# A change to a kernel

A Trainium2 kernel in Tile for eight cores. Each change is traced through the code before it is run; then its result is given, and at the end why.

## The inputs

From the reference program:

~~~python
D_MODEL = 1024
BATCH = 1
SEQ = 512
DEPTH = 1
HEAD_DIM = 64
N_HEADS = D_MODEL // HEAD_DIM
SB_HEADS = N_HEADS // 4
SWA_HEADS = N_HEADS // 2
SWA_KV_HEADS = SWA_HEADS // 4
MOBA_HEADS = N_HEADS - SB_HEADS - SWA_HEADS
SB_W = SB_HEADS * HEAD_DIM
SWA_W = SWA_HEADS * HEAD_DIM
SWA_KV_W = SWA_KV_HEADS * HEAD_DIM
MOBA_W = MOBA_HEADS * HEAD_DIM
MIX_W = SB_W + SWA_W + MOBA_W
IN_W = 3 * SB_W + SWA_W + 2 * SWA_KV_W + 3 * MOBA_W
Q_BLOCK = 128
WINDOW = 128
MOBA_BLOCK = 256
MOBA_TOPK = 3
NUM_BUCKETS = 32
MAX_DISTANCE = 128
BIAS_HEADS = SWA_HEADS + MOBA_HEADS
N_EXPERTS = 32
TOP_K = 4
D_FF = D_MODEL
SWIGLU_LIMIT = 7.0
SWIGLU_ALPHA = 1.702
MOE_BLOCK = 256
EPS = 1e-6
NEG = -1e30
kernel_name = "hymba_style_sb_swa_moba_moe_trunk"
_drawn_inputs = setup_float32
def setup_float32(seed: int = 0) -> dict:
    key = jax.random.key(0)
    ks = jax.random.split(key, 20)
    f32 = jnp.float32
    nrm = lambda k, shape, s: jax.random.normal(k, shape, f32) * s
    return {
        "x": nrm(ks[0], (BATCH, SEQ, D_MODEL), 1.0),
        "c": nrm(ks[1], (BATCH, D_MODEL), 1.0),
        "w_in": nrm(ks[2], (DEPTH, D_MODEL, IN_W), D_MODEL ** -0.5),
        "w_out": nrm(ks[3], (DEPTH, MIX_W, D_MODEL), MIX_W ** -0.5),
        "g_norm_mix": 1.0 + nrm(ks[4], (DEPTH, D_MODEL), 0.1),
        "g_norm_ffn": 1.0 + nrm(ks[5], (DEPTH, D_MODEL), 0.1),
        "g_group": 1.0 + nrm(ks[6], (DEPTH, MIX_W), 0.1),
        "w_mod": nrm(ks[7], (DEPTH, D_MODEL, 6 * D_MODEL), 0.5 * D_MODEL ** -0.5),
        "b_mod": nrm(ks[8], (DEPTH, 6 * D_MODEL), 0.02),
        "swa_sinks": nrm(ks[9], (DEPTH, SWA_HEADS), 1.0),
        "rel_bias": nrm(ks[10], (NUM_BUCKETS, BIAS_HEADS), 0.5),
        "w_router": nrm(ks[11], (DEPTH, D_MODEL, N_EXPERTS), D_MODEL ** -0.5),
        "b_router": nrm(ks[12], (DEPTH, N_EXPERTS), 0.01),
        "w_gate_up": nrm(ks[13], (DEPTH, N_EXPERTS, D_MODEL, 2 * D_FF), D_MODEL ** -0.5),
        "b_gate_up": nrm(ks[14], (DEPTH, N_EXPERTS, 2 * D_FF), 0.02),
        "w_down": nrm(ks[15], (DEPTH, N_EXPERTS, D_FF, D_MODEL), D_FF ** -0.5),
        "b_down": nrm(ks[16], (DEPTH, N_EXPERTS, D_MODEL), 0.02),
        "g_final": 1.0 + nrm(ks[17], (D_MODEL,), 0.1),
    }
def setup_float32(seed=0):
    import zlib
    import numpy as np
    out = dict(_drawn_inputs(seed))
    spreads = {}
    factors = {'swa_sinks': 4.415, 'b_router': 5.638, 'b_gate_up': 8.0, 'b_down': 8.0}
    for name, (base, spread) in spreads.items():
        noise = np.random.default_rng([zlib.crc32(name.encode()), seed]).standard_normal(out[name].shape)
        drawn = base * np.exp(spread * noise) if base else spread * noise
        out[name] = __import__('jax').numpy.asarray(drawn.astype(out[name].dtype))
    for name, factor in factors.items():
        out[name] = (out[name] * factor).astype(out[name].dtype)
    return out
def setup_inputs():
    return {k: jnp.asarray(v).astype(jnp.bfloat16) for k, v in setup_float32(0).items()}
~~~

## The kernel

This version passes the check below. Parts that the changes do not touch are left out, as marked.

~~~python
import math
import ml_dtypes
import numpy as np
import concourse.bass as bass
from concourse import mybir
from concourse.kernels.custom_comms.mesh import (
    tile_mesh_allgather_device,
    tile_mesh_alltoall_device,
)
BF = mybir.dt.bfloat16
F32 = mybir.dt.float32
I32 = mybir.dt.int32
AF = mybir.ActivationFunctionType
ALU = mybir.AluOpType
AX = mybir.AxisListType
C3 = ("core_a", "core_b", "hbm")
GROUPS = [list(range(8))]
NEGV = -1e30
EPS = 1e-6
P = 128
CAP = 96
JCAP = 72
N0 = 11
N1 = 5
def input_shard_spec():
    return {
        "c": (None, C3),
        "w_mod": (None, C3, None),
        "w_out": (None, None, "hbm"),
        "g_norm_ffn": (None, "hbm"),
        "g_final": ("hbm",),
        "swa_sinks": (None, C3),
    }
def _bucket(n):
    n = np.maximum(n, 0)
    nf = np.maximum(n, 1).astype(np.float32)
    large = 16 + (np.log(nf / np.float32(16)) / np.float32(math.log(8.0)) * np.float32(16)).astype(np.int32)
    return np.where(n < 16, n, np.minimum(large, 31))
# ... lines 39 to 55 left out
def kernel(tc, ins, outs):
# ... lines 57 to 63 left out
    csel = nc.inline_tensor(np.stack([np.tile(np.array([1.0 - (r % 2), r % 2, r, -(r % 2)]), (P, 1)) for r in range(8)]).astype(np.float32), name="csel")
    cbias = nc.inline_tensor(_bias_select().astype(bf), name="cbias")
    cov = nc.inline_tensor(np.concatenate([np.arange(32)[:, None], np.zeros((32, 2)), np.eye(32), np.tile(CAP + JCAP * np.arange(6), (32, 1)), np.tile(8 * np.arange(4), (32, 1))], 1).astype(np.float32), name="cov")
    scr = nc.dram_tensor("bias_scratch", [1, 1152], BF)
    def dep(a, b):
        tc.add_manual_dep(a.ins, b.ins.name, mybir.DependencyInfo(mybir.DependencyClass.Sync, mybir.DependencyReason.DATA), reason="dma throttle")
    def rsq(dst, src):
        nc.gpsimd.tensor_scalar(out=dst, in0=src, scalar1=EPS, scalar2=None, op0=ALU.add)
        nc.gpsimd.tensor_tensor(out=dst, in0=dst, in1=mhalf[:] if len(dst.shape) == 2 else mhalf[:].unsqueeze(2).to_broadcast([P, 4, 2]), op=ALU.pow)
# ... lines 73 to 76 left out
    def wload(dst, src, after=None):
# ... lines 78 to 93 left out
    with es:
        cst = es.enter_context(tc.sbuf_pool(name="cst", bufs=1))
        w01 = es.enter_context(tc.sbuf_pool(name="w01", bufs=2))
        cm = cst.tile([P, 5 * P], BF, name="cm")
        ident, anti, ntri, stri, iota = [cm[:, i * P:(i + 1) * P] for i in range(5)]
        cones = cst.tile([P, 2 * P + 2], BF, name="cones")
# ... lines 100 to 105 left out
        wz = cst.tile([P, 512], BF, name="wz")
        nc.gpsimd.memset(wz[:], 0.0)
        def warm(dst, n, lhs=None, rhs=None, after=None):
            for _ in range(n):
                w_ = tc.keep_in_program_order(nc.tensor.matmul(dst, lhsT=wz[:, 0:P] if lhs is None else lhs, rhs=wz[:] if rhs is None else rhs, start=True, stop=True))
                if after is not None:
                    dep(w_, after)
                    after = None
        hsel = cst.tile([P, 4], F32, name="hsel")
        x2 = cst.tile([P, 512], F32, name="x2")
        gfin = cst.tile([P, 512], BF, name="gfin")
        modT = cst.tile([P, 48], F32, name="modT")
        rb = cst.tile([P, 32], F32, name="rb")
        bT = cst.tile([P, 96], F32, name="bT")
        covt = cst.tile([32, 45], F32, name="covt")
        u_all = cst.tile([P, 8, 512], BF, name="u_all")
        r_all = cst.tile([P, 8, 34], F32, name="r_all")
        halfm = cst.tile([P, 16], F32, name="halfm")
# ... lines 124 to 126 left out
        def release(n, after=None):
            for _ in range(min(n, len(pend))):
                wload(*pend.pop(0), after)
                after = None
        def load_expert(idx, pool, halves=False, lazy=False):
# ... lines 132 to 136 left out
            for hf in range(2):
                for which in range(2):
                    w = pool.tile([P, 8, 512], BF, name=f"gu{hf}{which}")
# ... lines 140 to 142 left out
            for hf in range(2):
                w = pool.tile([P, 8, 512], BF, name=f"dn{hf}")
# ... lines 145 to 154 left out
        with tc.sbuf_pool(name="att", bufs=1) as at, tc.psum_pool(name="psA", bufs=1) as ps, contextlib.ExitStack() as es3, contextlib.ExitStack() as es2:
            def bank(tag, dt=F32):
                return ps.tile([P, 512 if dt == F32 else 1024], dt, name=tag, bufs={"z": 2, "s": 4, "t": 2}[tag])
            er = es2.enter_context(tc.sbuf_pool(name="early", bufs=1))
            ct = er.tile([P, 1], BF, name="ct")
            nc.sync.dma_start(out=ct[:], in_=ins["c"][0].rearrange("(p o) -> p o", o=1))
            wmod = er.tile([P, 6144], BF, name="wmod")
            nc.sync.dma_start(out=wmod[:, 0:2048], in_=ins["w_mod"][0][:, 0:2048])
            vec = er.tile([60, P], BF, name="vec")
# ... lines 164 to 166 left out
            xt = er.tile([P, 4, 1024], BF, name="xt")
# ... lines 168 to 170 left out
            win = er.tile([P, 8, 576], BF, name="win")
            wv = ins["w_in"][0].rearrange("(k p) f -> p k f", p=P)
            starts = [hd * 64 + 256, hd * 64 + 1792, hd * 64, hd * 64 + 1536, pid * 64 + 768, par * 64 + 1280, hd * 64 + 512, par * 64 + 1408, hd * 64 + 2048]
            tcol = at.tile([33, 2], BF, name="tcol")
            nc.vector.memset(tcol[:], 1.0)
            cb = er.tile([33, 1152], BF, name="cb")
# ... lines 177 to 183 left out
            cact = at.tile([P, 1], BF, name="cact")
            nc.scalar.activation(cact[:], ct[:], AF.Silu)
            tc.keep_in_program_order(nc.scalar.preload_act_table_set("natural_log_exp_and_others"))
            vecT = at.tile([P, 60], F32, name="vecT")
            bmodT = vecT[:, 0:48]
            def mod_mine(c0, c1, tag, keep=False):
                n = c1 - c0
                pm = bank("t")
                for j in range(n):
                    m_ = nc.tensor.matmul(pm[:, j:j + 1], lhsT=wmod[:, (c0 + j) * P:(c0 + j + 1) * P], rhs=cact[:], start=True, stop=True)
                    if keep and j == 0:
                        tc.keep_in_program_order(m_)
                mine = at.tile([P, n], F32, name=f"mine{tag}")
                cp = nc.vector.tensor_copy(mine[:], pm[:, 0:n])
                allm = at.tile([P, 8, n], F32, name=f"allm{tag}")
                tile_mesh_allgather_device(tc, allm[:], mine[:], "R p f -> S p R f", replica_groups=GROUPS)
                return cp, allm
# ... lines 201 to 207 left out
            A1 = at.tile([P, 8], F32, name="A1")
            a1i = nc.vector.scalar_tensor_tensor(out=A1[:], in0=modT[:, 8:16], scalar=1.0, in1=vecT[:, 48:56], op0=ALU.add, op1=ALU.mult)
            ssq = at.tile([P, 4], F32, name="ssq")
            xn = er.tile([P, 4, 1024], BF, name="xn")
            xres = at.tile([P, 512], BF, name="xres")
            rstd = at.tile([P, 4], F32, name="rstd")
            epsb = cst.tile([P, 1], F32, name="epsb")
            nc.vector.memset(epsb[:], EPS)
            mhalf = cst.tile([P, 4], F32, name="mhalf")
            nc.vector.memset(mhalf[:], -0.5)
            hT = er.tile([P, 8, 512], BF, name="hT")
# ... lines 219 to 239 left out
            vrow = er.tile([1, 1152], BF, name="vrow")
# ... lines 241 to 244 left out
            ggrow = er.tile([16, 64], BF, name="ggrow")
            nc.sync.dma_start(out=ggrow[:], in_=ins["g_group"][0].rearrange("(a b) -> a b", b=64))
            nc.sync.dma_start(out=hsel[:], in_=csel[bass.ds(pid, 1)].rearrange("a p t -> (a p) t"))
            gfrow = at.tile([1, 512], BF, name="gfrow")
            nc.sync.dma_start(out=gfrow[:], in_=ins["g_final"][:].unsqueeze(0))
            nmsb = at.tile([P, 768], BF, name="nmsb")
            kq = er.tile([P, 768], F32, name="kq")
# ... lines 252 to 254 left out
            sinkc = at.tile([P, 1], BF, name="sinkc")
            nc.sync.dma_start(out=sinkc[:], in_=ins["swa_sinks"][0:1, 0:1].to_broadcast([P, 1]))
            tc.keep_in_program_order(nc.sync.dma_start(out=scr[:, :], in_=vrow[:]))
            bsw = at.tile([P, 256], BF, name="bsw")
            bmb = at.tile([P, 768], BF, name="bmb")
            scf = scr[:, :]
            def hankel(off, step, n):
                return bass.AP(tensor=scf.tensor, offset=off, ap=[[step, P], [1, n]])
            wo = at.tile([P, 8, 512], BF, name="wo")
# ... lines 264 to 267 left out
            wr = at.tile([P, 8, 32], BF, name="wr")
            small.append((wr[:], ins["w_router"][0].rearrange("(k p) e -> p k e", p=P)))
            brb = at.tile([P, 32], BF, name="brb")
            small.append((brb[:], ins["b_router"][0:1, :].to_broadcast([P, 32])))
            bgu = at.tile([96, P], BF, name="bgu")
# ... lines 273 to 286 left out
            recv = at.tile([P, 8, P], BF, name="recv")
            qs = at.tile([P, 256], BF, name="qs")
            kk = at.tile([P, 512], BF, name="kk")
            qw = at.tile([64, 512], BF, name="qw")
            kw = at.tile([64, 512], BF, name="kw")
            v = at.tile([P, 4, 192], BF, name="v")
            def projT(c0, rhs, n):
                pp = bank("s")
                for o in range(0, n, 256):
                    for k in range(8):
                        nc.tensor.matmul(pp[:, o:o + 256], lhsT=win[:, k, c0:c0 + P], rhs=rhs(k, o), start=k == 0, stop=k == 7)
                return pp
# ... lines 299 to 307 left out
            sinkc32 = at.tile([P, 1], F32, name="sinkc32")
            tc.keep_in_program_order(nc.gpsimd.tensor_copy(sinkc32[:], sinkc[:]))
            for w_ in (4, 2, 1):
                nc.gpsimd.tensor_tensor(out=allb[:, 0:w_], in0=allb[:, 0:w_], in1=allb[:, w_:2 * w_], op=ALU.add)
            nc.gpsimd.tensor_tensor(out=modT[:, 16:48], in0=allb[:, 0], in1=bmodT[:, 16:48], op=ALU.add)
            half = at.tile([P, 32], F32, name="half")
            nc.gpsimd.tensor_scalar(out=half[:], in0=modT[:, 16:48], scalar1=hsel[:, 0:1], scalar2=None, op0=ALU.mult)
            half2 = at.tile([P, 32], F32, name="half2")
            nc.gpsimd.tensor_scalar(out=half2[:], in0=modT[:, 16:48], scalar1=hsel[:, 1:2], scalar2=None, op0=ALU.mult)
            hv, hv2 = [a[:].rearrange("p (q h k) -> p q h k", h=2, k=4) for a in (half, half2)]
            nc.gpsimd.tensor_tensor(out=halfm[:].rearrange("p (q k) -> p q k", k=4), in0=hv[:, :, 0], in1=hv2[:, :, 1], op=ALU.add)
            A2h = at.tile([P, 4], F32, name="A2h")
            nc.gpsimd.tensor_scalar(out=A2h[:], in0=sc2h, scalar1=1.0, scalar2=None, op0=ALU.add)
            nc.gpsimd.tensor_tensor(out=A2h[:], in0=A2h[:], in1=vecT[:, 56:60], op=ALU.mult)
            dgs = []
            for n_, col in enumerate((gt1h, A2h[:])):
                dg = at.tile([P, 4, P], BF, name=f"dg{n_}")
                for k in range(4):
                    nc.gpsimd.tensor_scalar(out=dg[:, k, :], in0=ident, scalar1=col[:, k:k + 1], scalar2=None, op0=ALU.mult)
                dgs.append(dg)
            shb = at.tile([P, 8], BF, name="shb")
            nc.gpsimd.tensor_copy(shb[:], modT[:, 24:32])
            for t in range(4):
                pvv = bank("t")
                for k in range(8):
                    nc.tensor.matmul(pvv[:, 0:192], lhsT=hT[:, k, t * P:(t + 1) * P], rhs=win[:, k, 384:576], start=k == 0, stop=k == 7)
                if t % 2 == 0:
                    nc.scalar.copy(v[:, t, :], pvv[:, 0:192])
                else:
                    v_i = nc.vector.tensor_copy(v[:, t, :], pvv[:, 0:192])
            pv = bank("t", BF)
            tc.keep_in_program_order(nc.tensor.transpose(pv[0:64, 0:16], ggrow[:], ident[0:16, 0:16]))
            ggT = at.tile([P, 8], F32, name="ggT")
            nc.vector.tensor_copy(ggT[0:64, 0:4], pv[0:64, 0:4])
# ... lines 342 to 344 left out
            zreg = [za[:, 0:256], za[:, 256:512], zb[:, 0:128], zb[:, 128:256]]
            tc.keep_in_program_order(nc.tensor.matmul(za[:, :], lhsT=ident, rhs=nmsb[:, 0:512], start=True, stop=False, skip_group_check=True))
            tc.keep_in_program_order(nc.tensor.matmul(zb[:, 0:256], lhsT=ident, rhs=nmsb[:, 512:768], start=True, stop=False, skip_group_check=True))
            for kb in range(4):
                q = qs[0:64, 0:256] if kb < 2 else qs[0:64, 128:256]
# ... lines 350 to 358 left out
            for i in range(4):
                c0 = 128 if i == 0 else 0
                nc.tensor.matmul(swr[i], lhsT=anti, rhs=bsw[:, c0:256], start=True, stop=False, skip_group_check=True)
                nc.tensor.matmul(swr[i], lhsT=qw[:, i * P:(i + 1) * P], rhs=kw[:, (i - 1) * P + c0:(i + 1) * P], start=False, stop=True, skip_group_check=True)
            es2.close()
            w2 = es4.enter_context(tc.sbuf_pool(name="w2", bufs=1, side="right", reuse_waits="tile"))
            lt = es3.enter_context(tc.sbuf_pool(name="late", bufs=1))
            ea = lt.tile([P, 768], F32, name="ea")
            sp = lt.tile([P, 768], BF, name="sp")
            nmx = lt.tile([P, 8], F32, name="nmx")
            mx = lt.tile([P, 4], F32, name="mx")
            sm = lt.tile([P, 8], F32, name="sm")
            es_ = lt.tile([P, 4], F32, name="es_")
# ... lines 372 to 375 left out
            pm = lt.tile([P, 768], BF, name="pm")
# ... lines 377 to 380 left out
            for tt, n, o in ((0, 256, 0), (1, 512, 256)):
                nc.scalar.activation(pm[:, o:o + n], mbs[tt][:, 0:n], AF.Exp, bias=nmx[:, tt:tt + 1], accum_out=sm[:, tt:tt + 1])
            nc.vector.tensor_reduce(out=mx[:, 0:1], in_=swr[0], axis=AX.X, op=ALU.max)
            nc.vector.tensor_reduce(out=mx[:, 1:2], in_=swr[1], axis=AX.X, op=ALU.max)
            nc.vector.tensor_reduce(out=mx[:, 2:4], in_=sw23[:, :].rearrange("p (a b) -> p a b", a=2), axis=AX.X, op=ALU.max)
            nc.vector.tensor_scalar(out=nmx[:, 2:6], in0=mx[:], scalar1=sinkc32[:], scalar2=-1.0, op0=ALU.max, op1=ALU.mult)
            pw = lt.tile([P, 4, 256], BF, name="pw")
            for i in range(4):
                c0 = 128 if i == 0 else 0
                nc.scalar.activation(pw[:, i, c0:256], swr[i], AF.Exp, bias=nmx[:, 2 + i:3 + i], accum_out=sm[:, 2 + i:3 + i])
            nc.scalar.activation(es_[:], nmx[:, 2:6], AF.Exp, bias=sinkc32[:])
            nc.vector.reciprocal(sm[:, 0:2], sm[:, 0:2])
# ... lines 393 to 395 left out
            for kb in range(4):
                nc.tensor.matmul(zreg[kb], lhsT=ntri, rhs=spr[kb], start=False, stop=False, skip_group_check=True)
                for k2 in range(kb + 1, 4):
                    dst = zreg[kb]
                    if kb < 2 and k2 >= 2:
                        dst = zreg[kb][:, 128:256]
                    nc.tensor.matmul(dst, lhsT=nones, rhs=spr[k2], start=False, stop=k2 == 3, skip_group_check=True)
            aT = lt.tile([P, 768], BF, name="aT")
            nc.scalar.activation(aT[:, 0:512], za[:, :], AF.Exp)
            nc.scalar.activation(aT[:, 512:768], zb[:, 0:256], AF.Exp)
            gt1b = lt.tile([P, 512], BF, name="gt1b")
            A2b = lt.tile([P, 512], F32, name="A2b")
            for dst, dg in zip((gt1b[:], A2b[:]), dgs):
                pb = bank("t")
                nc.tensor.matmul(pb[:, :], lhsT=ones, rhs=dg[:].rearrange("p a b -> p (a b)"), start=True, stop=True)
                nc.scalar.copy(dst, pb[:, :])
            nc.vector.tensor_tensor(out=sm[:, 2:6], in0=sm[:, 2:6], in1=es_[:], op=ALU.add)
            nc.vector.reciprocal(sm[:, 2:6], sm[:, 2:6])
# ... lines 414 to 416 left out
            pmT = lt.tile([P, 6, P], BF, name="pmT")
            tp = bank("t", BF)
            for b in range(6):
                nc.tensor.transpose(tp[:, b * P:(b + 1) * P], pm[:, b * P:(b + 1) * P], ident)
            nc.vector.tensor_copy(pmT[:].rearrange("p a b -> p (a b)"), tp[:, 0:768])
            pwT = lt.tile([P, 8, P], BF, name="pwT")
            tp = bank("t", BF)
            for b in range(1, 8):
                nc.tensor.transpose(tp[:, b * P:(b + 1) * P], pw[:, b // 2, (b % 2) * P:(b % 2 + 1) * P], ident)
            pwt_i = nc.scalar.copy(pwT[:, 1:4].rearrange("p a b -> p (a b)"), tp[:, 128:512])
            nc.vector.tensor_copy(pwT[:, 4:8].rearrange("p a b -> p (a b)"), tp[:, 512:1024])
            src = lt.tile([P, 8, P], BF, name="src")
            srcv = src[:].rearrange("p (t d) f -> p d t f", d=2)
            def to_src(dst, s):
                nc.vector.tensor_copy(dst[:, 0], s)
                nc.vector.tensor_copy(dst[:, 1], dst[:, 0])
            omb = bank("s")
            for tt, bs in ((0, (0, 1)), (1, (2, 3, 4, 5))):
                for n_, b in enumerate(bs):
                    nc.tensor.matmul(omb[0:64, tt * P:(tt + 1) * P], lhsT=v[:, n_, 128:192], rhs=pmT[:, b, :], start=n_ == 0, stop=n_ == len(bs) - 1, skip_group_check=True)
            to_src(srcv[0:64, :, :, 64:128], omb[0:64, 0:256].rearrange("p (t i) -> p t i", i=64))
            osb = bank("s")
# ... lines 439 to 453 left out
            rrow = lt.tile([1, 64], BF, name="rrow")
            nc.vector.tensor_copy(rrow[:, 0:32], pr[0:1, 0:32])
            nc.vector.tensor_tensor(out=rrow[:, 32:64], in0=pr[0:1, 0:32], in1=rrow[:, 0:32], op=ALU.subtract)
            pr = bank("t")
            for k in range(2):
# ... lines 459 to 461 left out
            nc.tensor.matmul(pb[:, :], lhsT=ones[0:1, :], rhs=gfrow[:], start=True, stop=True)
            nc.vector.tensor_copy(gfin[:], pb[:, :])
            pb = bank("t", BF)
            nc.tensor.transpose(pb[:, 0:96], bgu[:], ident[0:96, 0:96])
            nc.vector.tensor_copy(bT[:], pb[:, 0:96])
            bup = bT[:, 0:64].rearrange("p (e a) -> p e a", a=16)[:, :, 8:16]
            nc.gpsimd.tensor_scalar(out=bup, in0=bup, scalar1=1.0, scalar2=None, op0=ALU.add)
            for j in range(8):
                wsc = nc.scalar.activation(wo[:, j, :], wo[:, j, :], AF.Identity, scale=ggT[:, j:j + 1])
                dep(wsc, pwt_i)
            for j in range(4):
                wg_ = nc.vector.tensor_tensor(out=wo[:, 2 * j:2 * j + 2, :], in0=wo[:, 2 * j:2 * j + 2, :], in1=gt1b[:].unsqueeze(1).to_broadcast([P, 2, 512]), op=ALU.mult)
                dep(wg_, src_i)
            release(N1, src_i)
            tile_mesh_alltoall_device(tc, recv[:], src[:], replica_groups=GROUPS)
            sq = lt.tile([P, 4, 256], BF, name="pw")[:].rearrange("p a b -> p (a b)").rearrange("p (a b) -> p a b", b=P)
            mg = lt.tile([P, 8, P], BF, name="pwT")
            nc.scalar.activation(sq[64:128], recv[64:128], AF.Square)
            rv = recv[0:64].rearrange("p (j h) f -> p j h f", h=2)
            for g in range(2):
# ... lines 482 to 484 left out
            def lhs(a, g, j):
                return a[64:128, j, :] if g == 2 else a[0:64, 4 * g + j, :]
# ... lines 487 to 493 left out
            rs = lt.tile([P, 4], F32, name="rs")
# ... lines 495 to 498 left out
            for g in range(2):
                for j in range(4):
                    nc.tensor.matmul(pg_[g][:, :], lhsT=lhs(mg, g, j), rhs=wo[0:64, 4 * g + j, :], start=j == 0, stop=j == 3)
                    nc.tensor.matmul(pg_[2][:, :], lhsT=lhs(recv, 2, 4 * g + j), rhs=wo[64:128, 4 * g + j, :], start=j == 0 and g == 0, stop=j == 3 and g == 1)
            nc.vector.scalar_tensor_tensor(out=x2[:], in0=pg_[0][:, :], scalar=rs[:, 0:1], in1=xres[:], op0=ALU.mult, op1=ALU.add)
            nc.vector.scalar_tensor_tensor(out=x2[:], in0=pg_[1][:, :], scalar=rs[:, 1:2], in1=x2[:], op0=ALU.mult, op1=ALU.add)
            nc.vector.scalar_tensor_tensor(out=x2[:], in0=pg_[2][:, :], scalar=rs[:, 2:3], in1=x2[:], op0=ALU.mult, op1=ALU.add)
            pay = lt.tile([P, 512], BF, name="pay")
            payf = lt.tile([P, 34], F32, name="payf")
            uT = lt.tile([P, 768], BF, name="sp")
            ujunk = lt.tile([P, 768], BF, name="aT")
            nc.vector.tensor_tensor(out=pay[:, 0:512], in0=x2[:], in1=A2b[:], op=ALU.mult)
            tile_mesh_allgather_device(tc, u_all[:], pay[:], "R p f -> S p R f", replica_groups=GROUPS, stream="half0")
            nc.scalar.activation(ujunk[:, 0:512], x2[:], AF.Square, accum_out=payf[:, 32:33])
            nc.vector.memset(payf[:, 33:34], 0.0)
            tp = bank("t", BF)
            for k in range(4):
                nc.tensor.transpose(tp[:, k * P:(k + 1) * P], pay[:, k * P:(k + 1) * P], ident)
            nc.vector.tensor_copy(uT[:, 0:512], tp[:, 0:512])
            pl = bank("t")
# ... lines 519 to 522 left out
            gate = lt.tile([P, 1], F32, name="gate")
            gate_i = tc.keep_in_program_order(nc.gpsimd.memset(gate[:], 0.0))
            release(24, gate_i)
        moe = es.enter_context(tc.sbuf_pool(name="moe", bufs=1, reuse_waits="tile"))
        psm = es.enter_context(tc.psum_pool(name="psM", bufs=2))
        wt[2] = load_expert(pid * 4 + 2, w2)
        wt[3] = load_expert(pid * 4 + 3, w01)
        ufv = r_all[:].rearrange("p (t d) f -> p t d f", d=2)
        tiny = lambda n, name, dt=F32: moe.tile([P] + list(n), dt, name=name)
        lg = tiny([4, 34], "lg")
        nc.vector.tensor_tensor(out=lg[:], in0=ufv[:, :, 0, :], in1=ufv[:, :, 1, :], op=ALU.add)
        rst2 = tiny([4], "rst2")
        nc.scalar.activation(rst2[:], lg[:, :, 32], AF.Ln, bias=epsb[:], scale=1.0 / 1024)
        nc.scalar.activation(rst2[:], rst2[:], AF.Exp, scale=-0.5)
        L = tiny([4, 32], "L")
        nc.vector.tensor_tensor(out=L[:], in0=lg[:, :, 0:32], in1=rst2[:].unsqueeze(2).to_broadcast([P, 4, 32]), op=ALU.mult)
        nc.vector.tensor_tensor(out=L[:], in0=L[:], in1=rb[:].unsqueeze(1).to_broadcast([P, 4, 32]), op=ALU.add)
        m8 = tiny([4, 8], "m8")
        for t in range(4):
            nc.vector.max(out=m8[:, t, :], in_=L[:, t, :])
        mk = tiny([1, 4, 32], "mk", BF)
        nc.vector.tensor_tensor(out=mk[:, 0], in0=L[:], in1=m8[:, :, 3:4].to_broadcast([P, 4, 32]), op=ALU.is_ge)
        warm(psm.tile([P, 512], F32, name="gu", bufs=4)[:, :], 9, rhs=u_all[:, 7, :])
        pp = psm.tile([P, 512], F32, name="g")
        nc.tensor.matmul(pp[:, 0:128], lhsT=stri, rhs=mk[:, 0].rearrange("p a b -> p (a b)"), start=True, stop=False, skip_group_check=True)
        for t in range(3):
            nc.tensor.matmul(pp[:, (t + 1) * 32:128], lhsT=ones, rhs=mk[:, 0, t:t + 1, :].to_broadcast([P, 3 - t, 32]), start=False, stop=t == 2, skip_group_check=True)
        posp = tiny([4, 32], "posp")
        nc.vector.scalar_tensor_tensor(out=posp[:], in0=pp[:, 0:128].rearrange("p (a b) -> p a b", a=4), scalar=1.0, in1=mk[:, 0], op0=ALU.add, op1=ALU.mult)
        poso = tiny([4, 4], "poso")
        nc.vector.tensor_scalar(out=poso[:], in0=posp[:, :, bass.ds(pid * 4, 4)], scalar1=-1.0, scalar2=None, op0=ALU.add)
        ex = tiny([4, 40], "ex")
        nc.vector.tensor_tensor(out=ex[:, :, 0:32], in0=L[:], in1=m8[:, :, 0:1].to_broadcast([P, 4, 32]), op=ALU.subtract)
        nc.vector.tensor_tensor(out=ex[:, :, 32:40], in0=m8[:], in1=m8[:, :, 0:1].to_broadcast([P, 4, 8]), op=ALU.subtract)
        nc.scalar.activation(ex[:], ex[:], AF.Exp)
        tc.keep_in_program_order(nc.scalar.preload_act_table_set("sigmoid_and_others"))
        wsum = tiny([4], "wsum")
        nc.vector.tensor_reduce(out=wsum[:], in_=ex[:, :, 32:36], axis=AX.X, op=ALU.add)
        nc.vector.reciprocal(wsum[:], wsum[:])
        wts = tiny([4, 32], "wts")
        nc.vector.tensor_tensor(out=wts[:], in0=ex[:, :, 0:32], in1=wsum[:].unsqueeze(2).to_broadcast([P, 4, 32]), op=ALU.mult)
        wtso = tiny([4, 4], "wtso")
        nc.vector.tensor_copy(wtso[:], wts[:, :, bass.ds(pid * 4, 4)])
        ow4 = tiny([4, 4 * CAP], "ow4", BF)
        yT4 = tiny([8, 4 * CAP], "yT4", BF)
        def mm4(pairs, rhs, cap, n, loop, keep=False):
            if loop:
                with tc.For_i(0, 4) as i4:
                    for pg, wf in pairs:
                        for k in range(n):
                            nc.tensor.matmul(pg[:, bass.ds(i4 * cap, cap)], lhsT=wf(k, bass.ds(i4 * P, P)), rhs=rhs(k), start=k == 0, stop=k == n - 1, skip_group_check=True)
                return
            for pg, wf in pairs:
                for i4 in range(4):
                    for k in range(n):
                        m_ = nc.tensor.matmul(pg[:, i4 * cap:(i4 + 1) * cap], lhsT=wf(k, slice(i4 * P, (i4 + 1) * P)), rhs=rhs(k), start=k == 0, stop=k == n - 1, skip_group_check=True)
                        if keep and i4 == 0 and k == 0:
                            tc.keep_in_program_order(m_)
        def v4(pg, cap):
            return pg[:, 0:4 * cap].rearrange("p (a b) -> p a b", a=4)
        def stage_a(pos, w, sfx="", pool=moe, cap=CAP, ow=None):
            oh = pool.tile([P, 4, cap], BF, name="oh" + sfx, bufs=2 if not sfx else 1)
            if ow is None:
                ow = pool.tile([P, 4, cap], BF, name="ow" + sfx, bufs=1)
            for t in range(4):
                nc.vector.tensor_scalar(out=oh[:, t, :], in0=iota[:, 0:cap], scalar1=pos[t], scalar2=rst2[:, t:t + 1], op0=ALU.is_equal, op1=ALU.mult)
            for t in range(4):
                nc.vector.tensor_scalar(out=ow[:, t, :], in0=iota[:, 0:cap], scalar1=pos[t], scalar2=w[t], op0=ALU.is_equal, op1=ALU.mult)
            xT = pool.tile([P, 8, cap], BF, name="xT" + sfx, bufs=2 if not sfx else 1)
            for hf in range(2):
                pgt = psm.tile([P, 512], F32, name="g")
                mm4([(pgt, lambda t, sl, hf=hf: u_all[:, 2 * t + hf, sl])], lambda t: oh[:, t, :], cap, 4, sfx == "x")
                pg = v4(pgt, cap)
                if hf == 0:
# ... lines 597 to 601 left out
        def stage_b(xT, groups, sfx="", pool=moe, cap=CAP, mid=None):
            g = pool.tile([P, 8, cap], BF, name="gt" + sfx, bufs=2 if not sfx else 1)
            u = pool.tile([P, 8, cap], BF, name="ut" + sfx, bufs=1)
            sg = pool.tile([P, 8, cap], BF, name="sg" + sfx, bufs=1)
            for hf, (wg, wu, b1, b2) in enumerate(groups):
                if hf and mid:
                    mid()
                hs = slice(hf * 4, hf * 4 + 4)
                pgs = {}
                if sfx == "x":
                    pgs = [psm.tile([P, 512], F32, name="g") for _ in range(2)]
                    mm4([(p_, lambda k, sl, w=w: w[:, k, sl]) for p_, w in zip(pgs, (wg, wu))], lambda k: xT[:, k, :], cap, 8, True)
                for n_, (dst, w, b) in enumerate(((g, wg, b1), (u, wu, b2))):
                    if sfx == "x":
                        pg = pgs[n_]
                    else:
                        pg = psm.tile([P, 512], F32, name="gu", bufs=4)
                        mm4([(pg, lambda k, sl, w=w: w[:, k, sl])], lambda k: xT[:, k, :], cap, 8, False, keep=hf == 1 and mid is not None)
                    nc.vector.tensor_tensor(out=dst[:, hs], in0=v4(pg, cap), in1=b.unsqueeze(2).to_broadcast([P, 4, cap]), op=ALU.add)
                    if dst is g:
# ... lines 622 to 627 left out
        def stage_c(g, dn, b2, yT):
            for hf in range(2):
                py = psm.tile([P, 4, CAP], F32, name="gu", bufs=4)
                for d4 in range(4):
                    for f in range(8):
                        nc.tensor.matmul(py[:, d4, :], lhsT=dn[hf][:, f, d4 * P:(d4 + 1) * P], rhs=g[:, f, :], start=f == 0, stop=f == 7, skip_group_check=True)
                for d4 in range(4):
                    d = hf * 4 + d4
                    if hf == 0:
                        nc.scalar.activation(yT[:, d, :], py[:, d4, :], AF.Identity, bias=b2[:, d:d + 1], scale=modT[:, 40 + d:41 + d])
                    else:
                        nc.vector.tensor_scalar(out=yT[:, d, :], in0=py[:, d4, :], scalar1=modT[:, 40 + d:41 + d], scalar2=b2[:, d:d + 1], op0=ALU.mult, op1=ALU.add)
        def stage_d(s):
            cs = slice(s * P, (s + 1) * P)
            owT = moe.tile([P, 512], BF, name=f"owT{s}")
            y = moe.tile([P, 1024], BF, name=f"y{s}")
            pt = psm.tile([P, 1024], BF, name="g")
            for t in range(4):
                nc.tensor.transpose(pt[:, t * P:(t + 1) * P], ow4[:, t, cs], ident)
            nc.vector.tensor_copy(owT[:], pt[:, 0:512])
            pt = psm.tile([P, 1024], BF, name="y")
            for d in range(8):
                nc.tensor.transpose(pt[:, d * P:(d + 1) * P], yT4[:, d, cs], ident)
            nc.scalar.copy(y[:], pt[:, :])
            return owT, y
        def part(ow_y, d8):
            return ow_y[0][:, (d8 // 2) * P:(d8 // 2 + 1) * P], ow_y[1][:, (d8 % 2) * 512:(d8 % 2) * 512 + 512]
        col = lambda ap, e: [ap[:, t, e:e + 1] for t in range(4)]
        bg = lambda e: bT[:, e * 16:(e + 1) * 16]
        bg2 = tiny([4, 8], "bg2")
        nc.gpsimd.tensor_tensor(out=bg2[:], in0=bT[:, 64:96].rearrange("p (e d) -> p e d", d=8), in1=modT[:, 40:48].unsqueeze(1).to_broadcast([P, 4, 8]), op=ALU.mult)
        bdn = lambda e: bg2[:, e]
        tiles = {}
        sl4 = lambda i: slice(i * CAP, (i + 1) * CAP)
        tiles[0] = stage_a(col(poso, 0), col(wtso, 0), ow=ow4[:, :, sl4(0)])
        po = psm.tile([P, 512], F32, name="y")
        for t in range(4):
            nc.tensor.matmul(po[0:32, 0:1], lhsT=mk[:, 0, t, :], rhs=ones[:, 0:1], start=t == 0, stop=t == 3)
        over = moe.tile([32, 6], F32, name="over")
        nc.vector.tensor_tensor(out=over[:], in0=covt[:, 35:41], in1=po[0:32, 0:1].to_broadcast([32, 6]), op=ALU.is_lt)
        nov = moe.tile([32, 1], F32, name="nov")
        nc.vector.tensor_reduce(out=nov[:], in_=over[:], axis=AX.X, op=ALU.add)
        novb = moe.tile([32, 1], BF, name="novb")
        nc.vector.tensor_copy(novb[:], nov[:])
        po = psm.tile([P, 512], F32, name="y")
        nc.tensor.matmul(po[0:32, 0:1], lhsT=stri[0:32, 0:32], rhs=novb[:], start=True, stop=True)
        nc.tensor.matmul(po[:, 1:2], lhsT=ones[0:32, :], rhs=novb[:], start=True, stop=True)
        jstart = moe.tile([32, 1], F32, name="jstart")
        nc.vector.tensor_copy(jstart[:], po[0:32, 0:1])
        rnd = moe.tile([1, 6], F32, name="rnd")
        nc.vector.tensor_tensor(out=rnd[:, 0:4], in0=covt[0:1, 41:45], in1=po[0:1, 1:2].to_broadcast([1, 4]), op=ALU.is_lt)
        nc.vector.tensor_reduce(out=rnd[:, 5:6], in_=rnd[:, 0:4], axis=AX.X, op=ALU.add)
        nrnd = moe.tile([1, 1], I32, name="nrnd")
        nc.vector.tensor_copy(nrnd[:], rnd[:, 5:6])
        jcur = moe.tile([32, 1], F32, name="jcur")
        nc.vector.tensor_copy(jcur[:], hsel[0:32, 2:3])
        def groups(gu, b):
            return [(gu[hf][0], gu[hf][1], b[:, hf * 4:hf * 4 + 4], b[:, 8 + hf * 4:12 + hf * 4]) for hf in range(2)]
        def job(pool, sfx):
            t32 = lambda n, name, dt=F32: pool.tile([32, n], dt, name=name + sfx)
            pt_ = lambda n, name, dt=F32: pool.tile([P] + list(n), dt, name=name + sfx)
            d = t32(1, "jd")
            nc.vector.tensor_tensor(out=d[:], in0=jcur[:], in1=jstart[:], op=ALU.subtract)
            s1 = t32(1, "js")
            nc.vector.tensor_tensor(out=s1[:], in0=d[:], in1=nov[:], op=ALU.is_lt)
# ... lines 693 to 699 left out
            pj = psm.tile([P, 512], F32, name="y")
# ... lines 701 to 703 left out
            je = pool.tile([1, 1], I32, name="je" + sfx)
            nc.vector.tensor_copy(je[:], jv[0:1, 0:1])
            ereg = nc.values_load(je[0:1, 0:1], engines=[mybir.EngineType.SP, mybir.EngineType.Pool], min_val=0, max_val=31, skip_runtime_bounds_check_because="the index of one of 32 experts")
            bj = pool.tile([24, P], BF, name="bj" + sfx)
            nc.gpsimd.dma_start(out=bj[0:16, :], in_=ins["b_gate_up"][0, bass.ds(ereg, 1)].rearrange("e (a b) -> (e a) b", b=P))
            nc.gpsimd.dma_start(out=bj[16:24, :], in_=ins["b_down"][0, bass.ds(ereg, 1)].rearrange("e (a b) -> (e a) b", b=P))
            bd = None
            if not sfx:
                bd = pool.tile([8, P], BF, name="bd")
                nc.gpsimd.dma_start(out=bd[:], in_=ins["b_down"][0, bass.ds(ereg, 1)].rearrange("e (a b) -> (e a) b", b=P))
            gu, dn = load_expert(ereg, w01, halves=True)
            sl = jv[:, 3:35].unsqueeze(1).to_broadcast([P, 4, 32])
            tmp = pt_([4, 32], "jtmp")
# ... lines 717 to 725 left out
            pb = psm.tile([P, 1024], BF, name="y")
            nc.tensor.transpose(pb[:, 0:24], bj[:], ident[0:24, 0:24])
            bjT = pt_([24], "bjT")
            nc.vector.tensor_copy(bjT[:, 0:8], pb[:, 0:8])
            nc.vector.tensor_scalar(out=bjT[:, 8:16], in0=pb[:, 8:16], scalar1=1.0, scalar2=None, op0=ALU.add)
            nc.vector.tensor_tensor(out=bjT[:, 16:24], in0=pb[:, 16:24], in1=modT[:, 40:48], op=ALU.mult)
            c1 = lambda ap: [ap[:, t:t + 1] for t in range(4)]
            return c1(jp), c1(jw), groups(gu, bjT[:, 0:16]), dn, bjT, bd
        def round_down(g, ow, dn, bjT, pool):
            owT = pool.tile([JCAP, 512], BF, name="owTjx")
            y = pool.tile([JCAP, 1024], BF, name="yjx")
            yT = pool.tile([P, 8, JCAP], BF, name="yTjx")
            pt = psm.tile([P, 1024], BF, name="g")
            for t in range(4):
                nc.tensor.transpose(pt[0:JCAP, t * P:(t + 1) * P], ow[:, t, :], ident)
            nc.vector.tensor_copy(owT[:], pt[0:JCAP, 0:512])
            pys = [psm.tile([P, 512], F32, name="g") for _ in range(2)]
            mm4([(p_, lambda f, sl, w=w: w[:, f, sl]) for p_, w in zip(pys, dn)], lambda f: g[:, f, :], JCAP, 8, True)
            for d in range(8):
                nc.vector.tensor_scalar(out=yT[:, d, :], in0=v4(pys[d // 2 % 2], JCAP)[:, d // 4 * 2 + d % 2, :], scalar1=modT[:, 40 + d:41 + d], scalar2=bjT[:, 16 + d:17 + d], op0=ALU.mult, op1=ALU.add)
            pt = psm.tile([P, 1024], BF, name="y")
            for d in range(8):
                nc.tensor.transpose(pt[0:JCAP, d * P:(d + 1) * P], yT[:, d, :], ident)
            nc.vector.tensor_copy(y[:], pt[0:JCAP, :])
            return owT, y
        def job_part(o, c, d8):
            return o[0][:, (d8 // 2) * P:(d8 // 2 + 1) * P], o[1 + c][:, (d8 % 2) * 256:(d8 % 2) * 256 + 256]
        act, oy = {}, {}
        for i in range(4):
            gu, dn = wt[i]
            act[i] = stage_b(tiles[i][0], groups(gu, bg(i)))
            if i == 0:
                jobp = job(moe, "")
# ... lines 759 to 766 left out
            if i == 2:
                es4.close()
                fp = es.enter_context(tc.sbuf_pool(name="fin", bufs=1, side="right", reuse_waits="tile"))
                tiny = lambda n, name, dt=F32: fp.tile([P] + list(n), dt, name=name)
                acc = tiny([8, 512], "acc", BF)
        oy[2] = stage_d(2)
        def own_parts(d8s):
            for d8 in d8s:
                pc = psm.tile([P, 512], F32, name="g" if d8 % 2 else "y")
                for e in range(3):
                    l, r_ = part(oy[e], d8)
                    tc.keep_in_program_order(nc.tensor.matmul(pc[:, :], lhsT=l, rhs=r_, start=e == 0, stop=e == 2))
                if d8 == 3:
                    nc.vector.tensor_copy(acc[:, d8, :], pc[:, :])
                else:
                    nc.scalar.copy(acc[:, d8, :], pc[:, :])
        gj = stage_b(tiles[4][0], jobp[2], "j", moe, JCAP, mid=lambda: own_parts(range(5)))
        own_parts((5, 6))
        rcv = tiny([8, 512], "rcv", BF)
        accj = [tiny([8, 256], f"accj{c}", BF) for c in range(2)]
        rcvj = [tiny([8, 256], f"rcvj{c}", BF) for c in range(2)]
        owTj = moe.tile([JCAP, 512], BF, name="owTj")
        pt = psm.tile([P, 1024], BF, name="g")
        for t in range(4):
            nc.tensor.transpose(pt[0:JCAP, t * P:(t + 1) * P], tiles[4][1][:, t, :], ident)
        nc.vector.tensor_copy(owTj[:], pt[0:JCAP, 0:512])
        dnj, bdj = jobp[3], jobp[5]
        keep = tc.keep_in_program_order
        halves = lambda ap: ap.rearrange("p (h c i) -> p c h i", h=2, c=2)
        yjs = []
        def job_c(c):
            yT = moe.tile([P, 4, JCAP], BF, name=f"yTj{c}")
            y = moe.tile([JCAP, 512], BF, name=f"yj{c}")
            py = psm.tile([P, 512], F32, name="gu", bufs=4)[:, 0:4 * JCAP].rearrange("p (a b) -> p a b", a=4)
            keep(nc.tensor.matmul(py, lhsT=bdj[:], rhs=halves(ident[0:8, 0:8])[:, c].unsqueeze(3).to_broadcast([8, 2, 2, JCAP]), start=True, stop=False, skip_group_check=True))
            for n_ in range(4):
                for f in range(8):
                    nc.tensor.matmul(py[:, n_, :], lhsT=dnj[c][:, f, n_ * P:(n_ + 1) * P], rhs=gj[:, f, :], start=False, stop=f == 7, skip_group_check=True)
            nc.vector.tensor_tensor(out=yT[:].rearrange("p (h i) t -> p h i t", h=2), in0=py.rearrange("p (h i) t -> p h i t", h=2), in1=halves(modT[:, 40:48])[:, c].unsqueeze(3).to_broadcast([P, 2, 2, JCAP]), op=ALU.mult)
            yjs.append((yT, y))
        def job_t(c):
            yT, y = yjs[c]
            pt = psm.tile([P, 1024], BF, name="g" if c else "y")
            for n_ in range(4):
                keep(nc.tensor.transpose(pt[0:JCAP, n_ * P:(n_ + 1) * P], yT[:, n_, :], ident))
            nc.vector.tensor_copy(y[:], pt[0:JCAP, 0:512])
        def job_parts(c, d4s):
            y = yjs[c][1]
            for d4 in d4s:
                pc = psm.tile([P, 512], F32, name="g" if d4 % 2 else "y")
                for h in range(2):
                    l, r_ = job_part((owTj, y, y), 0, 2 * d4 + h)
                    keep(nc.tensor.matmul(pc[:, h * 256:(h + 1) * 256], lhsT=l, rhs=r_, start=True, stop=True))
                dst = accj[c][:, 2 * d4:2 * d4 + 2, :].rearrange("p a b -> p (a b)")
                if d4 in ((1, 2) if c == 0 else (0, 2)):
                    nc.scalar.copy(dst, pc[:, :])
                else:
                    nc.vector.tensor_copy(dst, pc[:, :])
            if d4s[-1] == 3:
                tile_mesh_alltoall_device(tc, rcvj[c][:], accj[c][:], replica_groups=GROUPS, stream=f"half{c}")
        job_c(0)
        own_parts((7,))
        hold_i = nc.gpsimd.tensor_copy(acc[0:1, 0, 0:2], acc[0:1, 0, 0:2])
        dep(hold_i, jobq[-4])
        tile_mesh_alltoall_device(tc, rcv[:], acc[:], replica_groups=GROUPS)
        job_t(0)
        job_c(1)
        job_parts(0, (0, 1, 2))
        job_t(1)
        job_parts(0, (3,))
        job_parts(1, (0, 1, 2, 3))
        pf = [psm.tile([P, 512], F32, name="gu", bufs=4) for _ in range(2)]
        x3 = [tiny([256], f"x3{c}") for c in range(2)]
        fin = [tiny([256], f"fin{c}", BF) for c in range(2)]
        fall = [tiny([8, 512], "acc", BF)[:].rearrange("p a b -> p (a b)")[:, 0:2048].rearrange("p (a b) -> p a b", b=256), tiny([8, 256], "fall1", BF)[:]]
        ss = tiny([4], "ss")
        sall = tiny([8, 4], "sall")
        nc.vector.memset(ss[:], 0.0)
        def close(c, base, parts, pfc):
            n = len(parts)
            for i, p_ in enumerate(parts):
                for r in range(8):
                    nc.tensor.matmul(pfc[:, 0:256], lhsT=ident, rhs=p_[:, r, :], start=i == 0 and r == 0, stop=i == n - 1 and r == 7)
            nc.vector.tensor_tensor(out=x3[c][:], in0=pfc[:, 0:256], in1=base, op=ALU.add)
            sq_i = nc.scalar.activation(pfc[:, 256:512], x3[c][:], AF.Square, accum_out=ss[:, c:c + 1])
            fin_i = nc.vector.tensor_tensor(out=fin[c][:], in0=x3[c][:], in1=gfin[:, c * 256:c * 256 + 256], op=ALU.mult)
            if c == 1:
                dep(fin_i, sq_i)
                tile_mesh_allgather_device(tc, sall[:], ss[:], "R p f -> S p R f", replica_groups=GROUPS)
            tile_mesh_allgather_device(tc, fall[c], fin[c][:], "R p f -> S p R f", replica_groups=GROUPS, stream=f"half{c}")
        for c in range(2):
            close(c, x2[:, c * 256:c * 256 + 256], (rcv[:, :, c * 256:(c + 1) * 256], rcvj[c][:]), pf[c])
        nr = nc.values_load(nrnd[0:1, 0:1], min_val=0, max_val=4, skip_runtime_bounds_check_because="2048 assignments fill at most 21 jobs, eight a round")
        with tc.If(nr > 1):
            for c in range(2):
                nc.vector.memset(accj[c][:], 0.0)
            with tc.For_i(1, nr):
                nc.vector.tensor_scalar(out=jcur[:], in0=jcur[:], scalar1=8.0, scalar2=None, op0=ALU.add)
                jp, jw, grp, dn, bj_, _ = job(fp, "x")
                xT, ow = stage_a(jp, jw, "x", fp, JCAP)
                o = round_down(stage_b(xT, grp, "x", fp, JCAP), ow, dn, bj_, fp)
                for d8 in range(8):
                    pc = psm.tile([P, 512], F32, name="g")
                    l, r_ = part(o, d8)
                    nc.tensor.matmul(pc[:, :], lhsT=l, rhs=r_, start=True, stop=True)
                    for c in range(2):
                        nc.vector.tensor_tensor(out=accj[c][:, d8, :], in0=accj[c][:, d8, :], in1=pc[:, c * 256:(c + 1) * 256], op=ALU.add)
            for c in range(2):
                tile_mesh_alltoall_device(tc, rcvj[c][:], accj[c][:], replica_groups=GROUPS, stream=f"half{c}")
            for c in range(2):
                close(c, x3[c][:], (rcvj[c][:],), psm.tile([P, 512], F32, name="gu", bufs=4))
        fs = tiny([4], "fs")
        seen = tiny([2], "seen")
        seen_i = nc.vector.tensor_copy(seen[:], ss[:, 0:2])
        ld_i = tc.keep_in_program_order(nc.scalar.preload_act_table_set("natural_log_exp_and_others"))
        dep(ld_i, seen_i)
        nc.vector.tensor_reduce(out=fs[:], in_=sall[:].rearrange("p (t d) f -> p t (d f)", d=2), axis=AX.X, op=ALU.add)
        nc.scalar.activation(fs[:], fs[:], AF.Ln, bias=epsb[:], scale=1.0 / 1024)
        nc.scalar.activation(fs[:], fs[:], AF.Exp, scale=-0.5)
        ov = out[0].rearrange("(t p) (h c f) -> c p t h f", p=P, h=2, c=2)
        for c in range(2):
            ob = tiny([8, 256], f"accj{c}", BF)
            for t in (0, 3, 1, 2):
                sl = slice(2 * t, 2 * t + 2)
                if t < 3:
                    nc.vector.tensor_scalar(out=ob[:, sl, :], in0=fall[c][:, sl, :], scalar1=fs[:, t:t + 1], scalar2=None, op0=ALU.mult)
                else:
                    nc.scalar.activation(ob[:, sl, :], fall[c][:, sl, :], AF.Identity, scale=fs[:, t:t + 1])
            obv = ob[:].rearrange("p (t h) f -> p h t f", h=2)
            ts = slice(0, 4)
            if c == 0:
                for t in range(2):
                    nc.sync.dma_start(out=ov[c][:, t], in_=ob[:, 2 * t:2 * t + 2, :])
                ts = slice(2, 4)
            for h in range(2):
                (nc.scalar if h else nc.sync).dma_start(out=ov[c][:, ts, h], in_=obv[:, h, ts])
~~~

## The check

Each version is built for the chip and then run in the instruction-level simulator with its race detector on. The run must end, and the outputs must be finite and agree with the reference within bounds. A version can fail by a data race, a semaphore race, a deadlock, NaN or inf, wrong values, a read of memory that it has not written, or a refusal by the build. The simulator fills memory that was never written with NaN and refuses most reads of bytes that still belong to an earlier tile. Tile gives a tile its slot at its first write; tiles of one tag take their slots in the order in which the code first writes them, while other ready work may be reordered; a deadlock over slots is found when the kernel is built.

## Change 1, to the kernel above

~~~diff
--- before.py
+++ after.py
@@ -564,6 +564,9 @@
         wtso = tiny([4, 4], "wtso")
         nc.vector.tensor_copy(wtso[:], wts[:, :, bass.ds(pid * 4, 4)])
         ow4 = tiny([4, 4 * CAP], "ow4", BF)
+        x2b = tiny([2, 512], "x2b", BF)
+        nc.gpsimd.tensor_copy(x2b[:, 0], x2[:])
+        nc.gpsimd.tensor_tensor(out=x2b[:, 1], in0=x2[:], in1=x2b[:, 0], op=ALU.subtract)
         yT4 = tiny([8, 4 * CAP], "yT4", BF)
         def mm4(pairs, rhs, cap, n, loop, keep=False):
             if loop:
@@ -842,20 +845,19 @@
         ss = tiny([4], "ss")
         sall = tiny([8, 4], "sall")
         nc.vector.memset(ss[:], 0.0)
-        def close(c, base, parts, pfc):
-            n = len(parts)
-            for i, p_ in enumerate(parts):
-                for r in range(8):
-                    nc.tensor.matmul(pfc[:, 0:256], lhsT=ident, rhs=p_[:, r, :], start=i == 0 and r == 0, stop=i == n - 1 and r == 7)
-            nc.vector.tensor_tensor(out=x3[c][:], in0=pfc[:, 0:256], in1=base, op=ALU.add)
-            sq_i = nc.scalar.activation(pfc[:, 256:512], x3[c][:], AF.Square, accum_out=ss[:, c:c + 1])
-            fin_i = nc.vector.tensor_tensor(out=fin[c][:], in0=x3[c][:], in1=gfin[:, c * 256:c * 256 + 256], op=ALU.mult)
+        def close(c, terms, pfc):
+            for i, t_ in enumerate(terms):
+                nc.tensor.matmul(pfc[:, 0:256], lhsT=ident, rhs=t_, start=i == 0, stop=i == len(terms) - 1)
+            sq_i = nc.scalar.activation(pfc[:, 256:512], pfc[:, 0:256], AF.Square, accum_out=ss[:, c:c + 1])
+            nc.vector.tensor_tensor(out=fin[c][:], in0=pfc[:, 0:256], in1=gfin[:, c * 256:c * 256 + 256], op=ALU.mult)
             if c == 1:
-                dep(fin_i, sq_i)
                 tile_mesh_allgather_device(tc, sall[:], ss[:], "R p f -> S p R f", replica_groups=GROUPS)
             tile_mesh_allgather_device(tc, fall[c], fin[c][:], "R p f -> S p R f", replica_groups=GROUPS, stream=f"half{c}")
+        each = lambda ap: [ap[:, r, :] for r in range(8)]
         for c in range(2):
-            close(c, x2[:, c * 256:c * 256 + 256], (rcv[:, :, c * 256:(c + 1) * 256], rcvj[c][:]), pf[c])
+            cs = slice(c * 256, c * 256 + 256)
+            close(c, [x2b[:, i, cs] for i in range(2)] + each(rcv[:, :, cs]) + each(rcvj[c][:]), pf[c])
+            nc.scalar.copy(x3[c][:], pf[c][:, 0:256])
         nr = nc.values_load(nrnd[0:1, 0:1], min_val=0, max_val=4, skip_runtime_bounds_check_because="2048 assignments fill at most 21 jobs, eight a round")
         with tc.If(nr > 1):
             for c in range(2):
@@ -874,7 +876,14 @@
             for c in range(2):
                 tile_mesh_alltoall_device(tc, rcvj[c][:], accj[c][:], replica_groups=GROUPS, stream=f"half{c}")
             for c in range(2):
-                close(c, x3[c][:], (rcvj[c][:],), psm.tile([P, 512], F32, name="gu", bufs=4))
+                pfx = psm.tile([P, 512], F32, name="gu", bufs=4)
+                for r in range(8):
+                    nc.tensor.matmul(pfx[:, 256:512], lhsT=ident, rhs=rcvj[c][:, r, :], start=r == 0, stop=r == 7)
+                nc.vector.tensor_tensor(out=x3[c][:], in0=x3[c][:], in1=pfx[:, 256:512], op=ALU.add)
+                x3b = fp.tile([P, 2, 256], BF, name="x3b")
+                nc.vector.tensor_copy(x3b[:, 0], x3[c][:])
+                nc.vector.tensor_tensor(out=x3b[:, 1], in0=x3[c][:], in1=x3b[:, 0], op=ALU.subtract)
+                close(c, [x3b[:, i] for i in range(2)], psm.tile([P, 512], F32, name="gu", bufs=4))
         fs = tiny([4], "fs")
         seen = tiny([2], "seen")
         seen_i = nc.vector.tensor_copy(seen[:], ss[:, 0:2])
~~~

### Trace

1. The diff, hunk by hunk.
 - Hunk 1: a new `moe` tag `x2b`, [P, 2, 512] BF, 2048 bytes per partition. Two `nc.gpsimd` instructions write it from `x2`.
 - Hunk 2: `close` now takes a list of operands. The base enters through identity matmuls into `pfc[:, 0:256]`; `Square` and the `gfin` multiply read PSUM directly. `dep(fin_i, sq_i)` goes. `x3[c]` is now filled by a `nc.scalar.copy` after `close`.
 - Hunk 3: inside `tc.If(nr > 1)`, a new PSUM tile `pfx` (tag `gu`, 4 slots), an update of `x3[c]`, a new `fp` tag `x3b`, [P, 2, 256] BF, 1024 bytes, and a second `gu` tile handed to `close`.

2. `x2b`: who writes, and is it legal? `nc.gpsimd.tensor_copy(x2b[:, 0], x2[:])` and the subtract touch only SBUF, so the GpSimd bar on PSUM does not apply. `x2` has its last write in the third `scalar_tensor_tensor`, before the gather of `pay`. Both halves of `x2b` are written, columns 0 to 511. The second instruction reads what the first wrote; Tile tracks that read.

3. Value of the base. `x2b[:, 0]` is x2 rounded to bf16, and `x2b[:, 1]` the rounded remainder. Identity matmuls add both into fp32 PSUM, leaving an error near 2^-16 relative. That is well within output precision.

4. `close` for c = 0. The terms are 2 + 8 + 8 = 18, all [128, 256] BF. Trip 0 has `start=True`; trip 9 (`rcv` r = 7) has neither flag; trip 17 has `stop=True`. The output is 1 KiB in one 2 KiB bank and one group is open in it. Is `has_written` upset? Only trip 0 clears the bits, and columns 0:256 are all written by it. For c = 1, `cs` is 256:512 and the tile is `pf[1]`, another bank.

5. Does dropping `dep(fin_i, sq_i)` expose a collision? `Square` reads `pfc[:, 0:256]` and writes `pfc[:, 256:512]` on ScalarE; the multiply reads the same bank on VectorE, then `nc.scalar.copy(x3[c][:], pf[c][:, 0:256])` reads it. The Trainium skill's PSUM page says even two reads from different engines on one bank and quadrant collide. All three are accesses to one tracked tile, and Tile serializes a same-bank pair of two engines. The Square input and output are disjoint columns. VectorE has one PSUM input, `gfin` being SBUF.

6. Readers of `x3`. Formerly the VectorE add filled it; now the copy does, for both c, before the `If`. Its only remaining reader is `in0=x3[c][:]` in the overflow branch, so it is written first. `pf[c]` is a tracked tile, so it is held until that copy ends.

7. The overflow branch. `pfx[:, 256:512]` collects 8 matmuls, `start` at r = 0 and `stop` at r = 7. VectorE adds it to `x3` with one PSUM operand. `x3b[:, 0]` and `x3b[:, 1]` are both written before `close` multiplies them. Tag `gu` is asked for `pfx` and a second tile per c, 4 in all, over 4 slots. Earlier users end without needing later ones. `x3b` has one slot and two trips: the second write waits for the first `close` matmuls, which wait for nothing later. No cycle appears.

8. `ss` and gathers: `accum_out=ss[:, c:c + 1]` is still written for both c before `sall` is gathered at c == 1. The pair of gathers and their streams are unchanged.

9. Space. `fall[0]` borrows tag `acc` and `ob` borrows `accj`, so the room for 3072 more bytes must be summed. Sizes are bytes per partition, padded to 32. The Trainium skill's SBUF page gives 224 KiB less 16 KiB, about 208 KiB = 212992.
 - `cst`: `cm` 1280, `cones` 544, `wz` 1024, `hsel` 32, `x2` 2048, `gfin` 1024, `modT` 192, `rb` 128, `bT` 384, `covt` 192, `u_all` 8192, `r_all` 1088, `halfm` 64, `epsb` and `mhalf` 64: 16256.
 - `w01`: six 8192-byte tiles in two slots: 98304.

10. `moe`, open together with `fin`.
 - Router tiles `lg` to `wtso`: 3296. `ow4` 3072, `yT4` 6144.
 - `oh` and `xT`, two slots each: 4608. The `j` versions, whose results `tiles[4]` are used: 576 + 576 + 1152 = 2304.
 - `gt` 3072, `ut` 1536, `sg` 1536, and the `j` three 3456: 9600.
 - `owT0..2` and `y0..2`: 9216. `bg2` 128, seven tiny ones 224.
 - Job tiles in print 1216, and `jv`, `jp`, `jw` at least 224.
 - `owTj`, `yTj0/1`, `yj0/1`: 1024 + 1152 + 2048 = 4224.
 - Sum 44256; with `x2b` 46304.

11. `fin`, opened after `es4.close()` gives back `w2`'s 49152.
 - `acc` 8192, `rcv` 8192, `accj0/1` 8192, `rcvj0/1` 8192, `x3` 2048, `fin` 1024, `fall1` 4096, `ss`, `sall`, `fs`, `seen` 224: 40160.
 - The `x` job without `bd`: 960 + 224 = 1184. `stage_a` x 2304, `stage_b` x 3456, `round_down` 1024 + 2048 + 1152 = 4224.
 - Sum 51328; with `x3b` 52352.

12. Total before: 16256 + 98304 + 44256 + 51328 = 210144, which leaves 2848 bytes. Total after: 16256 + 98304 + 46304 + 52352 = 213216, which is 224 bytes over 212992. Can tags share bytes? Without `offset=`, tags in a pool share slots only by name, and `x2b` and `x3b` are new names. Both pools live to the end, one from each side. Any tiles on left-out lines of `job`, `stage_a` or `stage_b` only add to this. While `w2` is open instead of `fin`, 16256 + 98304 + 46304 + 49152 = 210016 fits, so the clash is between `moe` and `fin`.

13. Weighing. The arithmetic, banks and orders of the new `close` hold on the printed lines. The one finding is the space: 3072 new bytes against at most 2848 free. The margin is thin, and the skill's limit is given as approximate, so it is strong rather than certain. It would be met at allocation, before any run. The forecast is a refusal by the build for lack of SBUF space.

Verdict before the run: the build refuses it (chance of passing: 37 in 100).

### Result

The version was refused by the build.

~~~text
ValueError: Not enough space for pool "fin" with 51.53125 kb per partition, max_allocated=0 in MemoryType.SB. There was 50.34375 kb per partition left
Pool allocated at kernel.py:853
~~~

## Trying a fix

Step 12 found this clash. `fin` asks 51.53125 KiB (52768 bytes) against 50.34375 left (51552): 1216 short. Its `x3b` is 1024, so `moe`'s 2048-byte `x2b` must yield room too. `yT4`, dead after `stage_d(2)`, can lend its 6144 bytes to a later-written `x2b`.

~~~diff
--- before.py
+++ after.py
@@ -565,7 +565,4 @@
         nc.vector.tensor_copy(wtso[:], wts[:, :, bass.ds(pid * 4, 4)])
         ow4 = tiny([4, 4 * CAP], "ow4", BF)
-        x2b = tiny([2, 512], "x2b", BF)
-        nc.gpsimd.tensor_copy(x2b[:, 0], x2[:])
-        nc.gpsimd.tensor_tensor(out=x2b[:, 1], in0=x2[:], in1=x2b[:, 0], op=ALU.subtract)
         yT4 = tiny([8, 4 * CAP], "yT4", BF)
         def mm4(pairs, rhs, cap, n, loop, keep=False):
@@ -774,4 +771,7 @@
                 acc = tiny([8, 512], "acc", BF)
         oy[2] = stage_d(2)
+        x2b = moe.tile([P, 8, 4 * CAP], BF, name="yT4")[:].rearrange("p a b -> p (a b)")[:, 0:1024].rearrange("p (a b) -> p a b", b=512)
+        nc.gpsimd.tensor_copy(x2b[:, 0], x2[:])
+        nc.gpsimd.tensor_tensor(out=x2b[:, 1], in0=x2[:], in1=x2b[:, 0], op=ALU.subtract)
         def own_parts(d8s):
             for d8 in d8s:
~~~

Without its own tag `x2b` leaves 51552 + 2048 = 53600 bytes, and `fin` needs 52768, so 832 remain. The first write of `x2b` waits for the transposes in `stage_d(2)`, the last readers of `yT4`, and nothing they need waits for `x2b`. The two GpSimd writes now come later on the Pool queue. The main risk is a fault in the new `close` or the overflow branch that the refusal hid; it looks small. Chance of passing: 80 in 100.

The patched version passed the check.

The run confirms that the space fault is gone and shows no second one; it did not run on a chip. The patch cures the fault and keeps both halves of `x2b`. It gives up an early write: `x2b` now waits for the transposes of `stage_d(2)`. "must yield room too" is too strong, since any other 1216 bytes would do; `ow4`, 3072 bytes, could lend its slot likewise. That no left-out line reads `yT4` later is likely.

## Why change 1 failed

Pools that are open together share one partition's bytes, and a new tag adds its own slots; the refusal itself states need and room. Before the change a spare of 1856 bytes, 53600 left against 51744 needed, protected these lines. The change adds 3072 bytes, split over two such pools, and frees none. A tile that reuses a tag of its pool and is no larger than that tag's slots adds nothing.

On a chip. The build refuses this version, so no program exists and nothing reaches a chip.

The trace in hindsight. Steps 9 to 12 reached the real cause, and step 12 decided it.

The totals were low. Step 11's "with `x3b` 52352" is 416 less than the message's need. Step 12's "leaves 2848 bytes" is 1856, its "224 bytes over" is 1216, and step 13's "at most 2848 free" falls likewise. The remainder fits tiles on left-out lines, which step 12 said could only add, though the skill's limit is also approximate. `jv`, `jp` and `jw` in step 10 entered only as a floor, since the lines that make them are left out.

Step 6's "only remaining reader" is false: `tensor_copy(x3b[:, 0], x3[c][:])` and the subtract after it also read `x3`.

The first result settles that the space runs out at `fin`; that `x2b` in `moe` lowers what is left follows from the code. The patched version keeps the new `close` and passed, which bears out steps 3, 4, 5 and 8. No result shows whether the overflow branch of step 7 was taken.

To carry over. When a change adds or enlarges tags in pools that are open together in a nearly full SBUF, add up the growth of all of them, times the slots of each tag, and compare the sum with the free bytes; tiles on unprinted lines can only shrink the margin.
